# A change to a kernel

A Trainium2 kernel in Tile. Each change is traced through the code before it is run; then its result is given, and at the end why.

## The inputs

From the reference program:

~~~python
D_MODEL = 2048
BATCH = 1
SEQ = 512
DEPTH = 2
GRID_W = 64
CTX_LEN = 256
D_MIX = D_MODEL
MLA_V = 128
MLA_NOPE = 128
MLA_ROPE = 64
MLA_W = D_MIX // 2
MLA_HEADS = MLA_W // MLA_V
MLA_Q_RANK = 512
MLA_KV_RANK = 256
MLA_SCALE = (MLA_NOPE + MLA_ROPE) ** -0.5
MLA_QB = 128
LRU_W = D_MIX // 4
LRU_BLOCKS = 8
LRU_BW = LRU_W // LRU_BLOCKS
LRU_CONV = 4
LRU_C = 8.0
RET_HEADS = 4
RET_DH = 128
RET_W = RET_HEADS * RET_DH
RET_CHUNK = 128
RET_K_SCALE = RET_DH ** -0.5
ROPE_BASE = 10000.0
LN_EPS = 1e-5
RMS_EPS = 1e-6
ALPHA = (2 * DEPTH) ** 0.25
BETA = (8 * DEPTH) ** -0.25
SPLITS = (MLA_Q_RANK, MLA_KV_RANK, MLA_ROPE, MLA_W,
          LRU_W, LRU_W,
          RET_W, RET_W, RET_W, RET_W)
MIX_IN = sum(SPLITS)
kernel_name = 'hybrid_mla_rglru_retention_dit'
_drawn_inputs = setup_inputs
def setup_inputs(seed: int = 0) -> dict:
    key = jax.random.key(seed)
    ks = jax.random.split(key, 22)
    f32 = jnp.float32
    nrm = lambda k, shape, s: jax.random.normal(k, shape, f32) * s
    L = DEPTH
    u = jax.random.uniform(ks[17], (L, 2, LRU_W), f32, 0.9, 0.999)
    a0 = u ** (1.0 / LRU_C)
    lru_lambda = jnp.log(a0) - jnp.log1p(-a0)
    gamma0 = 1.0 - 2.0 ** (-5.0 - jnp.arange(RET_HEADS, dtype=f32))
    ret_decay = jnp.log(gamma0) - jnp.log1p(-gamma0) + nrm(ks[18], (L, 2, RET_HEADS), 0.05)
    return {
        'x': nrm(ks[0], (BATCH, SEQ, D_MODEL), 1.0),
        'c': nrm(ks[1], (BATCH, D_MODEL), 1.0),
        'ctx': nrm(ks[2], (BATCH, CTX_LEN, D_MODEL), 1.0),
        'c_ctx': nrm(ks[3], (D_MODEL,), 1.0),
        'w_ada': nrm(ks[4], (L, D_MODEL, 3 * D_MODEL), 0.5 * D_MODEL ** -0.5),
        'b_ada': nrm(ks[5], (L, 3 * D_MODEL), 0.02),
        'w_in': nrm(ks[6], (L, D_MODEL, MIX_IN), D_MODEL ** -0.5),
        'mla_q_norm_g': 1.0 + nrm(ks[7], (L, MLA_Q_RANK), 0.02),
        'mla_kv_norm_g': 1.0 + nrm(ks[8], (L, MLA_KV_RANK), 0.02),
        'mla_w_uq': nrm(ks[9], (L, MLA_Q_RANK, MLA_HEADS * (MLA_NOPE + MLA_ROPE)), MLA_Q_RANK ** -0.5),
        'mla_w_ukv': nrm(ks[10], (L, MLA_KV_RANK, MLA_HEADS * (MLA_NOPE + MLA_V)), MLA_KV_RANK ** -0.5),
        'lru_conv_w': nrm(ks[11], (L, LRU_CONV, LRU_W), LRU_CONV ** -0.5),
        'lru_conv_b': nrm(ks[12], (L, LRU_W), 0.02),
        'lru_w_r': nrm(ks[13], (L, 2, LRU_BLOCKS, LRU_BW, LRU_BW), LRU_BW ** -0.5),
        'lru_b_r': nrm(ks[14], (L, 2, LRU_W), 0.02),
        'lru_w_i': nrm(ks[15], (L, 2, LRU_BLOCKS, LRU_BW, LRU_BW), LRU_BW ** -0.5),
        'lru_b_i': nrm(ks[16], (L, 2, LRU_W), 0.02),
        'lru_lambda': lru_lambda,
        'ret_decay': ret_decay,
        'w_out': nrm(ks[19], (L, D_MIX, D_MODEL), BETA * D_MIX ** -0.5),
        'ln_g': 1.0 + nrm(ks[20], (L, D_MODEL), 0.02),
        'ln_b': nrm(ks[21], (L, D_MODEL), 0.02),
    }
def setup_inputs(seed=0):
    import zlib
    import numpy as np
    out = dict(_drawn_inputs(seed))
    spreads = {}
    factors = {'ctx': 3.165,
     'b_ada': 3.589,
     'mla_q_norm_g': 8.0,
     'mla_kv_norm_g': 8.0,
     'mla_w_uq': 8.0,
     'mla_w_ukv': 3.19,
     'lru_conv_b': 5.293,
     'lru_w_r': 3.268,
     'lru_b_r': 21.718,
     'lru_b_i': 8.0,
     'ret_decay': 21.992}
    for name, (base, spread) in spreads.items():
        noise = np.random.default_rng([zlib.crc32(name.encode()), seed]).standard_normal(out[name].shape)
        drawn = base * np.exp(spread * noise) if base else spread * noise
        out[name] = __import__('jax').numpy.asarray(drawn.astype(out[name].dtype))
    for name, factor in factors.items():
        out[name] = (out[name] * factor).astype(out[name].dtype)
    return out
~~~

## The kernel

This version passes the check below. Parts that the changes do not touch are left out, as marked.

~~~python
import math
from contextlib import ExitStack
import numpy as np
import concourse.bacc as bacc
import concourse.bass as bass
import concourse.tile as tile
from concourse import bass_utils, mybir
from concourse._compat import with_exitstack
F32 = mybir.dt.float32
F32R = mybir.dt.float32r
AF = mybir.ActivationFunctionType
OP = mybir.AluOpType
AX = mybir.AxisListType
P = 128
D = 2048
NK = D // P
DEPTH = 2
T_LAT = 512
T_CTX = 256
GRID_W = 64
ALPHA = (2 * DEPTH) ** 0.25
LN_EPS = 1e-5
RMS_EPS = 1e-6
MLA_SCALE = (128 + 64) ** -0.5
RET_SCALE = 128 ** -0.5
ROPE_BASE = 10000.0
# ... lines 27 to 38 stand in the diff
OFF = {"l": 0, "c": 512}
YORD = [8, 9, 10, 11, 12, 13, 14, 15, 0, 1, 2, 3, 4, 5, 6, 7]
PAR = {}
_n = 0
for _k, _w in (("b_ada", 48), ("conv_w", 16), ("conv_b", 4), ("b_r", 8), ("b_i", 8), ("lam", 8),
               ("dec", 8), ("qg", 4), ("kvg", 2), ("ln_g", 16), ("ln_b", 16)):
    PAR[_k] = (_n, _w)
    _n += _w
NPAR = _n
RET_PERM = np.array([(m // 32) * 64 + b * 32 + m % 32
# ... lines 49 to 64 left out
def mcols(kind, j):
    c = COL0[kind]
    if kind in ("ret_q", "ret_k"):
        return c + j * P + RET_PERM
    return c + j * P + np.arange(P)
@with_exitstack
def hybrid_kernel(ctx: ExitStack, tc: tile.TileContext, a, out_l):
    nc = tc.nc
    ep = ctx.enter_context
    cst = ep(tc.tile_pool(name="cst", bufs=1))
    wst = ep(tc.tile_pool(name="wst", bufs=3))
    whl = ep(tc.tile_pool(name="whl", bufs=5))
    adp = ep(tc.tile_pool(name="adp", bufs=3))
    bigp = ep(tc.tile_pool(name="bigp", bufs=2))
    lp = ep(tc.tile_pool(name="lp", bufs=48))
    cp = ep(tc.tile_pool(name="cp", bufs=50))
    smp = ep(tc.tile_pool(name="smp", bufs=2))
# ... lines 82 to 85 left out
    def nm(s):
        return f"{s}_{next(names)}"
    def LT(dt=F32):
        return lp.tile([P, 512], dt, name=nm("L"), tag="L")
    def CT(dt=F32):
        return cp.tile([P, 256], dt, name=nm("C"), tag="C")
    def ST(s, dt=F32):
        return LT(dt) if s == "l" else CT(dt)
    def BIG():
        return bigp.tile([P, 1552], F32, name=nm("big"), tag="big")
    def SM(w, tag, bufs=2):
        return smp.tile([P, w], F32, name=nm(tag), tag=tag, bufs=bufs)
# ... lines 98 to 128 left out
    V = Engine(nc.vector, 0.07, 0.00104)
# ... lines 130 to 132 left out
    def fetch(o, i):
        nc.sync.dma_start(o, i)
        dma_free[0] = max(dma_free[0], clk[0]) + elems(o) * 512 / 360e3
        ready[key(o)] = dma_free[0] + 2.2
    act = S.activation
    tt = V.tensor_tensor
    ts = V.tensor_scalar
    stt = V.scalar_tensor_tensor
    def copyA(o, i):
        act(o, i, AF.Copy)
# ... lines 143 to 147 left out
    def PA():
        return psum(psA, 1024, "A")
    def PB():
        return psum(psB, 512, "B")
    def pe_note(o, ins, dur):
        t = max([clk[0], 0.0 if key(o) in ready else touch.get(key(o), 0.0)]
                + [ready.get(key(v), 0.0) for v in ins])
        clk[0] = t + dur
        ready[key(o)] = clk[0] + 0.2
        for v in ins:
            touch[key(v)] = max(touch.get(key(v), 0.0), clk[0])
    def mm(o, w, r, **kw):
        n = r.shape[-1]
        full = r.dtype == F32
        pe_note(o, (w, r), max(n, 32) * (4 if full else 1) / 2400 / (4 if full and w.shape[-1] <= 32 else 1))
        nc.tensor.matmul(o, w, r, **kw)
    def transpose(o, i, k=P):
        pe_note(o, (i,), 0.11)
        nc.tensor.transpose(o, i, ident[0:k, 0:k])
# ... lines 167 to 170 left out
        tt(lo, src, hi.bitcast(F32), op=OP.subtract)
# ... lines 172 to 175 left out
        yield [r[s][0] for s in srcs]
# ... lines 177 to 179 left out
    class Weights:
        def __init__(self, srcs, packed):
            self.srcs, self.packed, self.n, self.st, self.hl, self.depth = srcs, packed, 0, {}, {}, 5
        def load(self, i):
            if i < len(self.srcs) and i not in self.st:
                st = wst.tile([P, 1024], F32, name=nm("ws"), tag="ws")
                fetch(st, self.srcs[i])
                self.st[i] = st
        def high(self, i):
            if i < 2 * len(self.srcs) and i not in self.hl:
                self.load(i // 2)
                hi = whl.tile([P, 512], F32R, name=nm("wh"), tag="wh")
                lo = whl.tile([P, 512], F32R, name=nm("wl"), tag="wl", bufs=4)
# ... lines 193 to 200 left out
        def low(self, i):
            if i in self.hl and self.hl[i][2] is not None:
                hi, lo, src = self.hl[i]
# ... lines 204 to 210 left out
        def part(self, t, n):
            return t.rearrange("p (k n c) -> p k n c", n=2, c=64)[:, :, n]
# ... lines 213 to 233 left out
    def spawn(g, alone=False, behind=None):
        bg.append([g, clk[0], alone, behind])
    def defer(d, f):
        later.append((clk[0] + d, f))
# ... lines 238 to 245 left out
    def resume(lst, t):
        try:
            t[1] = when(next(t[0]))
        except StopIteration:
# ... lines 250 to 252 left out
    def step():
        while later and later[0][0] <= clk[0]:
            later.pop(0)[1]()
        if agenda:
            agenda[0].go(False)
            if agenda[0].done():
                agenda.pop()
        for t in list(bg[:1 if any(t[2] for t in bg[:2]) else 2]):
            for _ in range(4):
                if t in bg and t[1] <= clk[0] and max(V.free, S.free) - clk[0] < (t[3] or SLACK[4 if busy[0] else 0]):
                    resume(bg, t)
        for t in list(lanes):
            if t[1] <= clk[0] and V.free - clk[0] < SLACK[3 if busy[0] else 2 if any(b[2] for b in bg) else 1]:
                resume(lanes, t)
# ... lines 267 to 272 stand in the diff
            step()
    def mm3(pss, wa, wb, xs, first, last, pause=None):
        for ps, (xh, xl) in zip(pss, xs):
            mm(ps, wa, xh, start=first, stop=False)
            mm(ps, wa, xl, start=False, stop=False)
        if pause:
            pause()
        for ps, (xh, xl) in zip(pss, xs):
            mm(ps, wb, xh, start=False, stop=last)
    ident = cst.tile([P, P], F32, name="ident")
    fetch(ident, a["ident"])
    cvec = cst.tile([P, NK, 2], F32, name="cvec")
    fetch(cvec, a["cc"])
    par = cst.tile([P, DEPTH, NPAR], F32, name="par")
    fetch(par, a["par"])
    ones = cst.tile([P, P], F32, name="ones")
    V.memset(ones, 1.0 / P)
    one32 = cst.tile([P, 32], F32, name="one32")
    V.memset(one32, 1.0)
    cond = LT().rearrange("p (k c) -> p k c", c=32)
    V.memset(cond, 0.0)
    cond2 = cst.tile([P, NK, 2], F32, name="cond2")
    act(cond2, cvec, AF.Silu)
    V.tensor_copy(cond[:, :, 0:2], cond2)
    lns = cst.tile([P, 1], F32, name="lns")
    V.memset(lns, math.log(RET_SCALE))
    tiny = cst.tile([P, 1], F32, name="tiny")
    V.memset(tiny, 1e-35)
    ada = [cst.tile([P, 48, 2], F32, name=f"ada{l}") for l in range(DEPTH)]
    GB = [cst.tile([P, 2, 2, NK], F32, name=f"gb{l}") for l in range(DEPTH)]
    spt = cst.tile([P, 16 * DEPTH], F32, name="spt")
    def pv(l, k, i, n=1):
        o = PAR[k][0] + i
        return par[:, l, o:o + n]
    class Ada:
# ... lines 308 to 311 left out
        def load(self, i, slot):
            while self.nl < min(i, len(self.todo)):
                self.before.pop(self.nl, int)()
                cbs, n, q = self.todo[self.nl]
                w = slot()
                fetch(w, a["wada"][cbs[n], :, q * 512:(q + 1) * 512])
                self.w[self.nl] = w
                self.nl += 1
        def steps(self, slot, ahead):
            cbs = self.todo[self.n][0]
            bank = PB()
            ps, pt = bank[:, 0:256], bank[:, 256:512]
            for n in range(len(cbs)):
                for q in range(0, 8, 2):
                    self.then.pop(self.n, int)()
                    self.load(self.n + ahead, slot)
                    for g in range(4):
                        w = self.w[self.n + g // 2]
                        mm(ps[32 * g:32 * g + 32, n * 256:n * 256 + 256], cond[:, 2 * q + g, :],
                           w[:, (g % 2) * 256:(g % 2) * 256 + 256], start=(q == 0), stop=(q == 6),
                           tile_position=(0, 32 * g))
                    for _ in range(2):
# ... lines 334 to 344 stand in the diff
            for n, cb in enumerate(cbs):
                v = pt[:, n * 256:n * 256 + 256].rearrange("p (k g r) -> p k r g", k=2, g=4)[:, :, 0:2, :]
                o = ada[0][:, 2 * cb:2 * cb + 2, :]
                V.tensor_reduce(o, v, axis=AX.X, op=OP.add)
                tt(o, o, pv(0, "b_ada", 2 * cb, 2).unsqueeze(2).to_broadcast([P, 2, 2]), op=OP.add)
    def ada_rest(blocks):
        todo = [(i, k) for i in range(len(blocks)) for k in range(NK)]
        w = {}
        def load(n):
            if n < len(todo):
                i, k = todo[n]
                w[n] = adp.tile([P, 512], F32, name=nm("aw"), tag="aw")
                fetch(w[n], a["wadb"][i, k])
        for n in range(3):
            load(n)
        yield w[0]
        for i, (l, b) in enumerate(blocks):
            cs = 1 if l == DEPTH - 1 and b >= 8 else 2
            acc = [adp.tile([P, 512], F32, name=nm("acc"), tag=f"acc{c}", bufs=1) for c in range(cs)]
            for k in range(NK):
                n = i * NK + k
                for c in range(cs):
                    sc = cond2[:, k, c:c + 1]
                    if k == 0:
                        ts(acc[c], w[n], sc, None, op0=OP.mult)
                    else:
                        stt(acc[c], w[n], sc, acc[c], op0=OP.mult, op1=OP.add)
                    yield 0
                del w[n]
                load(n + 3)
# ... lines 375 to 378 left out
            ps = PB()
# ... lines 380 to 395 left out
            bias = pv(l, "b_ada", 4 * b, 4).rearrange("p (h t) -> p h t", h=2)
            for c in range(cs):
                tt(o[:, :, :, c], ps[:, 0:2 * n].rearrange("p (t c h r) -> p c h t r", t=2, c=cs, h=2)[:, c, :, :, 0],
                   bias, op=OP.add)
# ... lines 400 to 423 left out
    def softplus_neg():
# ... lines 425 to 429 left out
        tt(e3, v, q3, op=OP.min)
        act(e, e, AF.Exp)
        yield e
        ts(s, e, 2.0, None, op0=OP.add)
        V.reciprocal(s, s)
        tt(s, s, e, op=OP.mult)
        tt(r, s, s, op=OP.mult)
        V.memset(acc, 2.0 / 19)
        yield r
        for k in range(8, -1, -1):
            tt(acc, acc, r, op=OP.mult)
            ts(acc, acc, 2.0 / (2 * k + 1), None, op0=OP.add)
            yield acc
        tt(acc, acc, s, op=OP.mult)
        ts(q, q, 0.0, None, op0=OP.max)
        tt(spt, q, acc, op=OP.add)
    def rsq(v, w):
        r, t = SM(w, "rsq_r"), SM(w, "rsq_t")
        act(t, v, AF.Sqrt)
        yield t
        V.reciprocal(r, t)
        tt(t, r, r, op=OP.mult)
        tt(t, t, v, op=OP.mult)
        ts(t, t, -0.5, 1.5, op0=OP.mult, op1=OP.add)
        tt(r, r, t, op=OP.mult)
        return r
    def fold(src, T):
        n = T // P
        ps = PB()
        for t in range(n):
            transpose(ps[:, t * P:(t + 1) * P], src[:, t * P:(t + 1) * P])
        o = SM(n, "fold")
        V.tensor_reduce(o, ps[:, :T].rearrange("p (t f) -> p t f", f=P), axis=AX.X, op=OP.add)
        return o
    def spread(col, n):
        ps = PB()
        for t in range(n):
            transpose(ps[:, t * P:(t + 1) * P], col[:, t:t + 1].to_broadcast([P, P]))
        return ps
    class Stat:
        def __init__(self, T, parts):
            self.T = T
            self.s, self.sd, self.qd, self.sq = (v[:, 0:T] for v in parts)
# ... lines 473 to 485 stand in the diff
                return
            G.tensor_tensor(self.sd, self.sd, z, op=OP.add)
            if j > 1:
                tt(self.qd, self.qd, self.sq, op=OP.add)
            act(self.sq, z, AF.Square)
            if j == NK - 1:
                tt(self.qd, self.qd, self.sq, op=OP.add)
        def finish(self, eps):
            n = self.T // P
            yield self.sd, self.qd
            s = fold(self.sd, self.T)
            q = fold(self.qd, self.T)
            mu, v, t = SM(n, "st_mu"), SM(n, "st_v"), SM(n, "st_t")
            ts(mu, s, 1.0 / D, None, op0=OP.mult)
            tt(t, mu, mu, op=OP.mult)
            ts(v, q, 1.0 / D, eps, op0=OP.mult, op1=OP.add)
            tt(v, v, t, op=OP.subtract)
            r = yield from rsq(v, n)
# ... lines 504 to 508 left out
            copyA(self.r, pr[:, :self.T])
            copyA(self.m, pm[:, :self.T])
            give(2)
            yield self.m
        def norm(self, z, pool=True):
            tt(z, z, self.r, op=OP.mult)
            (G if pool else V).tensor_tensor(z, z, self.m, op=OP.subtract)
    def dram(name, n, w, dt=F32):
        return [dr.tile([P, w], dt, name=f"{name}{i}", tag=f"{name}{i}") for i in range(n)]
    res = {s: dram(f"res_{s}", NK, NT[s]) for s in "lc"}
    yd = {(s, k): dram(f"y{k}_{s}", NK, NT[s]) for s in "lc" for k in "hl"}
    gd = {s: dram(f"g_{s}", 8, NT[s]) for s in "lc"}
    def store(o, i, d=2.0):
        defer(max(ready.get(key(i), 0.0) - clk[0], 0.0) + 0.2, lambda: nc.sync.dma_start(o, i))
    def spill_y(i, s, yh, yl):
        store(yd[s, "h"][i], yh.bitcast(F32))
        store(yd[s, "l"][i], yl.bitcast(F32))
    x = {}
    def xget(s, k):
        while (s, k) not in x:
            clk[0] += 0.5
            step()
        return x[s, k]
# ... lines 532 to 538 stand in the diff
        tt(xl, xm, xh.bitcast(F32), op=OP.subtract)
        x[s, j] = (xh, xl)
    OUT = [[(m, "lc" if m >= LATE else "l") for m in range(NK)] + [(m, "c") for m in range(LATE)],
           [(m, "l") for m in (*range(NK), *range(NK - SPLIT, NK))]]
    wsrc, packed = [], set()
    for l in range(DEPTH):
        wsrc += [a["wing"][l, j] for j in range(8)]
        tiles = iter(range(len(mtiles(l))))
        for kind, _ in mtiles(l):
            if kind == "mla_kr":
                packed.add(len(wsrc))
                wsrc += [a["wkr"][l]]
            else:
                i = next(tiles)
                wsrc += [a[f"win{l}"][i, b] for b in range(2)]
        wsrc += [a["wmla"][l, i] for i in range(10)]
        wsrc += [a["wout"][l, m, b] for m, _ in OUT[l] for b in range(2)]
    W = Weights(wsrc, packed)
    def project(xs, segs):
        ps = PA()
        o = {s: ps[:, OFF[s]:OFF[s] + NT[s]] for s in segs}
        for b in range(4):
            wh, wl = W.get()
            for kk in range(4):
                k = 4 * b + kk
                c = slice(kk * P, (kk + 1) * P)
                mm3([o[s] for s in segs], wh[:, c], wl[:, c], [xs(s, k) for s in segs], k == 0, k == NK - 1, step)
                step()
        return o
    def project_packed(xs, segs):
        ps = PA()
        o = {s: ps[:, OFF[s]:OFF[s] + NT[s]] for s in segs}
        for k in range(NK):
# ... lines 572 to 593 left out
        tt(sh, sh, cs[1], op=OP.mult)
        yield sw, sh
        tt(raw, sw, sh, op=OP.add)
# ... lines 597 to 602 left out
    def psplit(src, s):
        hl = pair(s)
# ... lines 605 to 607 left out
    def lru_pad(pss, b, scale=None):
# ... lines 609 to 617 left out
    def lru(l, j, pad, gate, segs):
        st = LT()
# ... lines 620 to 766 left out
    def ret_head(l, h, q, k, v, gate, segs):
# ... lines 768 to 770 left out
        T = yield from ret_decay(l, h)
        while not ("ok" in q and "ok" in k and "ok" in v):
            yield 0.6
        for s in segs:
# ... lines 775 to 825 left out
            st, mv = SM(nq * 6, "bst"), SM(nq * 2, "bmv")
# ... lines 827 to 851 left out
    def rms(l, gname, raw, out):
        n = len(raw)
        for s in raw[0]:
            b = BIG()
            acc, sq = b[:, 0:NT[s]], b[:, 512:512 + NT[s]]
# ... lines 857 to 893 left out
    class Attention:
# ... lines 895 to 908 left out
        def after(self, t, g, urgent=False):
# ... lines 910 to 996 left out
        def turn(self):
# ... lines 998 to 1005 left out
        def fill(self):
            self.project(*self.steps.pop(0))
# ... lines 1008 to 1021 left out
    class Unit:
# ... lines 1023 to 1066 left out
        def turn(self, kp):
# ... lines 1068 to 1077 left out
        def parts(self):
# ... lines 1079 to 1098 left out
        def gated(self, po):
            y = CT()
            hc = slice(self.hf * 256, (self.hf + 1) * 256)
# ... lines 1102 to 1107 left out
            copyA(yh[:, hc], y)
            yield yh
            tt(yl[:, hc], y, yh[:, hc].bitcast(F32), op=OP.subtract)
# ... lines 1111 to 1115 left out
    def y_load(s, i, y):
        yh, yl = pair(s)
        fetch(yh.bitcast(F32), yd[s, "h"][i])
        fetch(yl.bitcast(F32), yd[s, "l"][i])
        y[i] = (yh, yl)
    def yget(y, i):
        while i not in y:
# ... lines 1123 to 1125 left out
    def out_proj(l, y, stats):
        zs = {s: [] for s in stats}
        held = []
        def xs(s, k):
            if k == 2 and held:
                stats[held[0][0]].add(0, held.pop(0)[1])
            return yget(y[s], YORD[k])
        last = l == DEPTH - 1
        def finish():
            ms = range(NK - SPLIT, NK)
            z = [z for _, z in zs["l"]] + [ST("l") for _ in ms]
# ... lines 1137 to 1159 stand in the diff
            ps = project(xs, segs)
            for s in segs:
                i = 0 if s == "l" else 1
                stt(z[s], ps[s], ada[l][:, 32 + m, i:i + 1], z[s], op0=OP.mult, op1=OP.add)
                zs[s].append((m, z[s]))
                if len(zs[s]) == 1:
# ... lines 1166 to 1171 stand in the diff
        yield from stat.finish(LN_EPS / ALPHA ** 2)
        last = l == DEPTH - 1
        while not last and ("gb", l + 1) not in done:
            yield 0.5
# ... lines 1176 to 1182 stand in the diff
                yield z
                if not last:
                    h[m - 1] = x_high(l + 1, s, m - 1, z)
# ... lines 1186 to 1192 stand in the diff
                yield
    ep(tc.manual_schedule())
    AD = Ada([(b,) for b in (8, 9, 10, 11, 0, 12, 1, 13, 2, 14, 3, 15, 4, 5, 6, 7)])
    z0 = {"l": [], "c": []}
    def tokens(j2):
        for j in (2 * j2, 2 * j2 + 1):
            for s, src in (("l", a["xT"]), ("c", a["cT"])):
                z = ST(s)
                fetch(z, src[j])
                z0[s].append(z)
    for j in range(1, 8):
# ... lines 1204 to 1214 stand in the diff
        ps = PB()
        mm(ps[:, :NT[s]], ones, z0[s][0], start=True, stop=True)
        copyA(shift[s], ps[:, :NT[s]])
    sums = PB()
    squares = {s: [ST(s) for _ in range(4)] for s in "lc"}
    def center(j2):
        for j in (2 * j2, 2 * j2 + 1):
            for s in "lc":
                z = z0[s][j]
                tt(z, z, shift[s], op=OP.subtract)
                act(squares[s][j % 4], z, AF.Square)
    def add_up(j2):
        for j in (2 * j2, 2 * j2 + 1):
            for i, s in enumerate("lc"):
                for n, v in enumerate((z0[s][j], squares[s][j % 4])):
                    g = 64 * i + 32 * n
                    mm(sums[g:g + 32, :NT[s]], one32, v, start=j == 0, stop=j == NK - 1, tile_position=(0, g),
                       skip_group_check=True)
    rstd, rmean = {}, {}
    def statistics():
        sd = LT()
        V.memset(sd[64:128, 256:512], 0.0)
        copyA(sd[0:64], sums[0:64])
        copyA(sd[64:128, 0:256], sums[64:128, 0:256])
        yield
        yield
        yield
# ... lines 1242 to 1248 stand in the diff
            n = c.stop - c.start
            ts(mu[:, c], tot[:, 0:n, 2 * i], 1.0 / (D * 32), None, op0=OP.mult)
            ts(v[:, c], tot[:, 0:n, 2 * i + 1], 1.0 / (D * 32), LN_EPS, op0=OP.mult, op1=OP.add)
        tt(t, mu, mu, op=OP.mult)
        tt(v, v, t, op=OP.subtract)
        yield
        r = yield from rsq(v, 6)
        tt(mu, mu, r, op=OP.mult)
        yield
        for dst, col in ((rstd, r), (rmean, mu)):
            dst["l"] = LT()
            bc = spread(col[:, 0:4], 4)
            yield
            yield
            copyA(dst["l"], bc)
            yield
            yield
        bc = PB()
        for t in range(4):
            transpose(bc[:, t * P:(t + 1) * P], (r, mu)[t // 2][:, 4 + t % 2:5 + t % 2].to_broadcast([P, P]))
        yield
        for n, dst in enumerate((rstd, rmean)):
            dst["c"] = CT()
            copyA(dst["c"], bc[:, 256 * n:256 * n + 256])
        yield
    def group_psum():
# ... lines 1275 to 1281 stand in the diff
        for s, k in ks:
            xt[s, k] = pair(s)
            act(xt[s, k][0], z0[s][k], AF.Identity, scale=GB[0][:, "lc".index(s), 0, k:k + 1])
        for s, k in ks:
            stt(xt[s, k][1], z0[s][k], GB[0][:, "lc".index(s), 0, k:k + 1], xt[s, k][0].bitcast(F32),
                op0=OP.mult, op1=OP.subtract)
    def whole(j2):
        b_block(2 * j2, 2)
        ks = [(s, k) for k in (2 * j2, 2 * j2 + 1) for s in "lc"]
        for s, k in ks:
            z = z0[s][k]
            tt(z, z, rstd[s], op=OP.mult)
            tt(z, z, rmean[s], op=OP.subtract)
            yield
        h = []
        for s, k in ks:
            i = "lc".index(s)
            xm, (xh, xl) = ST(s), pair(s)
            act(xm, z0[s][k], AF.Identity, scale=GB[0][:, i, 0, k:k + 1], bias=GB[0][:, i, 1, k:k + 1])
            copyA(xh, xm)
            h.append((xm, xh, xl))
            yield
# ... lines 1304 to 1310 stand in the diff
            wh, wl = W.get()
            for j in range(4):
                c = slice(j * P, (j + 1) * P)
                v = {s: xs(s, k) for s in segs}
                for s in segs:
                    st_ = k == 0 and (s == "l" or j % 2 == 0)
                    mm(xps[j][s], wh[:, c], v[s][0], start=st_, stop=False, skip_group_check=True)
                    mm(xps[j][s], wh[:, c], v[s][1], start=False, stop=False, skip_group_check=True)
                pause()
                for s in segs:
                    mm(xps[j][s], wl[:, c], v[s][0], start=False, stop=k == NK - 1, skip_group_check=True)
                pause()
                step()
    def chain(*gs):
        for g in gs:
            yield from g
    def calls(*fs):
        for f in fs:
            f()
            yield
    center(0)
# ... lines 1332 to 1359 stand in the diff
        cv = cols.rearrange("p (k c) -> p k c", c=32)
        V.memset(cols, 0.0)
        for n in range(2):
            V.tensor_copy(cv[:, :, 2 * n:2 * n + 2], GB[0][:, :, n, :].rearrange("p i k -> p k i"))
        w = {}
        def load(k):
            w[k] = LT()
            fetch(w[k], a["wing"][0, k // 2, :, k % 2 * 512:k % 2 * 512 + 512])
        for k in range(4):
            load(k)
        yield cols
        yield from take(1)
        ps = PB()
        for q in range(4):
            yield [w[4 * q + g] for g in range(4)]
            for g in range(4):
                k = 4 * q + g
                mm(ps[32 * g:32 * g + 32, :], cv[:, k, :], w.pop(k), start=q == 0, stop=q == 3, tile_position=(0, 32 * g))
            if q < 3:
                for g in range(4):
                    load(4 * q + 4 + g)
        yield ps
        ev = LT()
        copyA(ev, ps)
        yield ev
        pt = PB()
        for j in range(4):
# ... lines 1387 to 1393 stand in the diff
        for j in range(4):
            for i, s in enumerate("lc"):
                z = pads[j][:, PAD[s] + 2:PAD[s] + 2 + NT[s]]
                stt(z, rmean[s], o[:, j, i:i + 1], z, op0=OP.mult, op1=OP.add)
                act(z, z, AF.Identity, bias=o[:, j, 2 + i:3 + i])
            yield pads[j]
    pads0 = []
    for j in range(4):
        if j % 2 == 0:
            b = BIG()
        if j == 2:
            for _ in chain(vec, whole(7)):
                pass
        pads0.append(b[:, 776 * (j % 2):776 * (j % 2) + 776])
        lru_pad(xps[j], pads0[j], rstd)
    for k in range(NK):
        for s in "lc":
            if k >= KEEP[s]:
                store(res[s][k], z0[s][k], 0)
    spawn(fix_pads(pads0), True)
    spawn(softplus_neg(), True)
    lanes.append([ada_rest([(0, 8 + b) for b in range(4)] + [(1, b) for b in range(12)]), 0.0])
    for l in range(DEPTH):
        last = l == DEPTH - 1
        qsegs = "l" if last else "lc"
# ... lines 1419 to 1424 left out
        for j in range(4):
            gates.append({})
            if l == 0:
                spawn(lru(l, j, pads[j], gates[j], qsegs), True)
# ... lines 1429 to 1479 left out
        at = Attention(l, qn, kvn, kr, cs2, qsegs, y["l"])
# ... lines 1481 to 1506 left out
        stats = {"l": Stat(T_LAT, [b0[:, 0:512], b0[:, 512:1024], b0[:, 1024:1536], b1[:, 0:512]])}
# ... lines 1508 to 1513 left out
def rope_table(dim):
    rows = T_LAT // GRID_W
# ... lines 1516 to 1524 left out
def host_arrays(x, c, ctx, c_ctx, w_ada, b_ada, w_in, mla_q_norm_g, mla_kv_norm_g, mla_w_uq, mla_w_ukv,
# ... lines 1526 to 1528 left out
    cont = np.ascontiguousarray
    def vec(v):
        v = np.asarray(v)
        return v.reshape(L, -1, P).transpose(2, 0, 1)
    A = {}
    A["xT"] = cont(np.asarray(x)[0].T.reshape(NK, P, T_LAT))
    A["cT"] = cont(np.asarray(ctx)[0].T.reshape(NK, P, T_CTX))
    A["cc"] = cont(np.stack([np.asarray(c)[0].reshape(NK, P), np.asarray(c_ctx).reshape(NK, P)], -1).transpose(1, 0, 2))
    dec = np.broadcast_to(np.asarray(ret_decay).reshape(L, 8)[None], (P, L, 8))
    parts = {"b_ada": vec(b_ada), "conv_w": vec(lru_conv_w), "conv_b": vec(lru_conv_b), "b_r": vec(lru_b_r),
             "b_i": np.roll(vec(lru_b_i), 64, 0), "lam": vec(lru_lambda), "dec": dec, "qg": vec(mla_q_norm_g),
             "kvg": vec(mla_kv_norm_g), "ln_g": vec(ln_g), "ln_b": vec(ln_b)}
    A["par"] = cont(np.concatenate([parts[k] for k in PAR], axis=2))
    w_ada = np.asarray(w_ada)
    A["wada"] = cont(w_ada[0, :, :4096].reshape(NK, P, 16, 256).transpose(2, 1, 0, 3)).reshape(16, P, NK * 256)
    wb = w_ada.reshape(L, NK, P, 12, 512).transpose(0, 3, 1, 2, 4)
    A["wadb"] = cont(np.concatenate([wb[0, 8:], wb[1]]))
    w_in = np.asarray(w_in)
    g = np.stack([w_in[l][:, COL0[k]:COL0[k] + 512] for l, k in enumerate(("lru_x", "lru_g"))])
    A["wing"] = cont(g.reshape(L, 8, 2, P, 512).transpose(0, 1, 3, 2, 4)).reshape(L, 8, P, 1024)
    A["wkr"] = cont(w_in[:, :, COL0["mla_kr"]:COL0["mla_kr"] + 64].reshape(L, NK, P, 64).transpose(0, 2, 1, 3)
                    ).reshape(L, P, 1024)
    for l in range(L):
        w = np.stack([w_in[l][:, mcols(*m)] for m in mtiles(l) if m[0] != 'mla_kr'])
        w = w.reshape(-1, 2, 8, P, P).transpose(0, 1, 3, 2, 4)
        A[f"win{l}"] = cont(w).reshape(-1, 2, P, 1024)
    gw = np.stack([np.asarray(lru_w_r), np.asarray(lru_w_i)], 2).reshape(L, 2, 2, 4, 2, 64, 64)
    gw = gw.transpose(0, 3, 4, 5, 1, 2, 6)
    gw = np.stack([gw[:, :, 0], gw[:, :, 1, :, :, ::-1]], 3).reshape(L, 4, 64, 512)
    A["gw"] = cont(np.concatenate([gw, gw], 2))
    uq = np.asarray(mla_w_uq).reshape(L, 4, P, 4, 2, 192)
    ukv = np.asarray(mla_w_ukv).reshape(L, 2, P, 4, 2, 256)
    qn = uq[..., :128].transpose(0, 3, 4, 2, 1, 5).reshape(L, 4, 2, P, 512)
    qr = uq[..., 128:].transpose(0, 3, 2, 1, 4, 5).reshape(L, 4, 1, P, 512)
    kn = ukv[..., :128].transpose(0, 3, 2, 4, 1, 5).reshape(L, 4, 1, P, 512)
    v = ukv[..., 128:].transpose(0, 3, 2, 1, 4, 5).reshape(L, 4, 1, P, 512)
    m = np.concatenate([kn, qr, qn, v], 2).reshape(L, 10, 2, P, 512)
# ... lines 1566 to 1571 stand in the diff
    A["rope"] = cont(np.stack([np.stack(ret), np.stack(mla)]))
    A["xtab"] = cont((np.arange(TX)[None, :] - np.arange(P)[:, None] - 640).astype(np.float32))
    return A
# ... lines 1575 to 1581 stand in the diff
    return nc
def kernel(**inputs):
    arrays = host_arrays(**inputs)
# ... lines 1585 to 1588 stand in the diff
~~~

## The check

Each version is built for the chip and then run in the instruction-level simulator with its race detector on. The run must end, and the outputs must be finite and agree with the reference within bounds. A version can fail by a data race, a semaphore race, a deadlock, NaN or inf, wrong values, a read of memory that it has not written, or a refusal by the build. The simulator fills memory that was never written with NaN and refuses most reads of bytes that still belong to an earlier tile. Tile gives a tile its slot at its first write; tiles of one tag take their slots in the order in which the code first writes them, while other ready work may be reordered; a deadlock over slots is found when the kernel is built. The race detector takes semaphore waits and drains, with what follows from them, as order. Queue order serves between TensorE's matmuls and transposes, except in the row-tile case below; on another engine it does not order a compute instruction's write after an earlier compute instruction's read, whatever the distance. It also counts as data races, when nothing orders them, two engines on one PSUM bank and 32-partition quadrant, reads included; two matmuls from different row tiles of one tiling mode into one bank and quadrant; and two Pool instructions in which different Q7 cores both read or both write the same 16 partitions, the cores being counted from each operand's start partition. A wait on an engine's compute instruction covers its earlier compute instructions. Most reads of SBUF or PSUM bytes last written under another tensor's name are refused, padding included.

## Change 1, to the kernel above

~~~diff
--- before.py
+++ after.py
@@ -27,12 +27,12 @@
 TX = 1408
 LATE = 8
 EARLY = (5, 6)
-SPLIT = 5
+SPLIT = 7
 POOL = (1, 3, 4, 6, 7)
 SLACK = [1.9, 0.3, -0.3, -0.5, 2.5]
-RING = (16, 16, 16, 14, 10, 8, 8, 8)
+RING = (15, 15, 15, 15, 13, 10, 8, 8)
 KEEP = {"l": 10, "c": 4}
-WHOLE = {3: (0,), 4: (1,), 5: (2, 3), 6: (4,), 7: (5, 6)}
+WHOLE = {3: (0, 1), 4: (2,), 5: (3,), 6: (4,), 7: (5, 6)}
 RANK = (2, 1, 0, 3)
 ROOM = 1.8
 NT = {"l": T_LAT, "c": T_CTX}
@@ -267,6 +267,12 @@
     def flush():
         while later:
             later.pop(0)[1]()
+    def run(g):
+        while True:
+            try:
+                next(g)
+            except StopIteration as e:
+                return e.value
     def drain():
         while bg:
             clk[0] += 0.5
@@ -334,11 +340,12 @@
                         self.w.pop(self.n)
                         self.n += 1
                     self.load(self.n + ahead, slot)
-                    yield 0
+            yield 0
+            yield 0
             ev = LT()[:, 0:256]
             copyA(ev, ps)
-            for _ in range(3):
-                yield 3
+            yield 3
+            yield 3
             for k in range(2 * len(cbs)):
                 transpose(pt[:, k * P:(k + 1) * P], ev[:, k * P:(k + 1) * P])
             yield 0
@@ -473,13 +480,14 @@
             self.r, self.m = self.s, self.sq
         def part(self, c):
             return Stat(c.stop - c.start, [v[:, c] for v in (self.s, self.sd, self.qd, self.sq)])
-        def add(self, j, z):
+        def add(self, j, z, shifted=False):
             T = self.T
             if j == 0:
                 ps = PB()
                 mm(ps[:, :T], ones, z, start=True, stop=True)
                 copyA(self.s, ps[:, :T])
-            tt(z, z, self.s, op=OP.subtract)
+            if not shifted:
+                tt(z, z, self.s, op=OP.subtract)
             if j == 0:
                 G.tensor_copy(self.sd, z)
                 act(self.qd, z, AF.Square)
@@ -532,7 +540,10 @@
     def x_high(l, s, j, z):
         i = 0 if s == "l" else 1
         xm, (xh, xl) = ST(s), pair(s)
-        ts(xm, z, GB[l][:, i, 0, j:j + 1], GB[l][:, i, 1, j:j + 1], op0=OP.mult, op1=OP.add)
+        if l > 0:
+            act(xm, z, AF.Identity, scale=GB[l][:, i, 0, j:j + 1], bias=GB[l][:, i, 1, j:j + 1])
+        else:
+            ts(xm, z, GB[l][:, i, 0, j:j + 1], GB[l][:, i, 1, j:j + 1], op0=OP.mult, op1=OP.add)
         copyA(xh, xm)
         return xm, xh, xl
     def x_low(s, j, xm, xh, xl):
@@ -1137,23 +1148,119 @@
             for m in ms:
                 fetch(z[m], res["l"][m])
             halved.update(v.tensor.name for v in (*z, stats["l"].sd, stats["l"].sq))
-            for c in (slice(0, T_CTX), slice(T_CTX, T_LAT)):
-                stat = stats["l"].part(c)
+            parts = [stats["l"].part(c) for c in (slice(0, T_CTX), slice(T_CTX, T_LAT))]
+            for n, stat in enumerate(parts):
+                c = (slice(0, T_CTX), slice(T_CTX, T_LAT))[n]
                 for m in ms:
                     ps = PA()[:, c]
                     for k in range(NK):
                         if k % 4 == 0:
                             wh, wl = W.get()
+                        if n == 0 and k == 10:
+                            tt(z[m], z[m], stats["l"].s, op=OP.subtract)
                         w = slice(k % 4 * P, k % 4 * P + P)
                         yh, yl = y["l"][YORD[k]]
                         mm3([ps], wh[:, w], wl[:, w], [(yh[:, c], yl[:, c])], k == 0, k == NK - 1)
                         step()
                     stt(z[m][:, c], ps, ada[l][:, 32 + m, 0:1], z[m][:, c], op0=OP.mult, op1=OP.add)
-                    stat.add(m, z[m][:, c])
-                spawn(norm_task(l, "l", [v[:, c] for v in z], stat, c), False, 4.0)
+                    if n == 0 or m < NK - 1:
+                        stat.add(m, z[m][:, c], True)
+                    if n == 1 and m < NK - 1:
+                        scaled(m, z[m])
+                    if n == 1 and m == NK - 2:
+                        tt(stat.qd, stat.qd, stat.sq, op=OP.add)
+                if n == 0:
+                    spawn(norm_task(l, "l", [v[:, c] for v in z], stat, c), False, 4.0)
+            close(l, z, parts[1], zg)
+        zg = {}
+        def scaled(m, z):
+            zg[m] = CT()
+            act(zg[m], z[:, T_CTX:], AF.Copy, scale=pv(l, "ln_g", m))
+        def close(l, z, stat, zg):
+            zl = z[NK - 1][:, T_CTX:]
+            n = stat.T // P
+            act(stat.sq, zl, AF.Square)
+            scaled(NK - 1, z[NK - 1])
+            free = [v for t in (PA(),) for v in (t[:, 0:512], t[:, 512:1024])] + [PB() for _ in range(3)]
+            st = PB()
+            units = [(t, q) for q in range(4) for t in range(n)]
+            bank = {}
+            def fill(u):
+                t, q = u
+                if not free:
+                    p = PA()
+                    free.extend((p[:, 0:512], p[:, 512:1024]))
+                bank[u] = free.pop(0)
+                for j in range(4):
+                    i = zg[4 * q + j][:, t * P:(t + 1) * P]
+                    pe_note(bank[u], (i,), 0.11)
+                    nc.tensor.matmul(bank[u][:, j * P:(j + 1) * P], i, ident, is_transpose=True, start=j == 0,
+                                     stop=False, skip_group_check=True)
+            def total(q, v, first):
+                for t in range(n):
+                    mm(st[:, 2 * t + q:2 * t + q + 1], v[:, t * P:(t + 1) * P], one32[:, 0:1],
+                       start=first and q == 0 and t == 0, stop=not first, skip_group_check=True)
+            total(0, stat.sd, True)
+            total(1, stat.qd, True)
+            fill(units[0])
+            fill(units[1])
+            total(0, zl, False)
+            fill(units[2])
+            total(1, stat.sq, False)
+            for u in units[3:5]:
+                fill(u)
+            mv = SM(2 * n, "mv", 1).rearrange("p (t q) -> p t q", q=2)
+            v, t_ = SM(n, "st_v"), SM(n, "st_t")
+            sv = st[:, 0:2 * n].rearrange("p (t q) -> p t q", q=2)
+            ts(mv[:, :, 0], sv[:, :, 0], -1.0 / D, None, op0=OP.mult)
+            ts(v, sv[:, :, 1], 1.0 / D, LN_EPS / ALPHA ** 2, op0=OP.mult, op1=OP.add)
+            tt(t_, mv[:, :, 0], mv[:, :, 0], op=OP.mult)
+            tt(v, v, t_, op=OP.subtract)
+            r = run(rsq(v, n))
+            tt(mv[:, :, 1], v, r, op=OP.mult)
+            hl = smp.tile([P, n, 2, 3], F32R, name=nm("hl"), tag="hl", bufs=1)
+            V.tensor_copy(hl[:, :, :, 0:2], mv.unsqueeze(3).to_broadcast([P, n, 2, 2]))
+            tt(hl[:, :, :, 2], mv, hl[:, :, :, 0].bitcast(F32), op=OP.subtract)
+            p = PA()
+            rows = p[0:6, 0:n * P]
+            free.append(p[:, 512:1024])
+            fill(units[5])
+            lhs = CT(F32R)[0:6]
+            for t in range(n):
+                transpose(rows[:, t * P:(t + 1) * P], hl[:, t].rearrange("p q h -> p (q h)").bitcast(F32))
+            V.tensor_copy(lhs, rows)
+            for i, u in enumerate(units):
+                if u not in bank:
+                    fill(u)
+                t, q = u
+                for c in range(2):
+                    mm(bank[u][:, c * 256:c * 256 + 256], lhs[:, t * P:(t + 1) * P], gbr[2 * q + c],
+                       start=False, stop=c == 1, skip_group_check=True)
+                o = LT()
+                if i % 2:
+                    act(o, bank[u], AF.Identity, scale=r[:, t:t + 1])
+                else:
+                    ts(o, bank[u], r[:, t:t + 1], None, op0=OP.mult)
+                nc.sync.dma_start(out_l[1].rearrange("(t p c) -> t p c", p=P, c=D)[t][:, q * 512:q * 512 + 512], o)
+        gbr = []
+        def norm_rows():
+            sel = CT()[0:6]
+            fetch(sel[:, 0:2], a["sel"])
+            for i in range(8):
+                w, h, lo = CT()[0:6], CT(F32R)[0:6], CT()[0:6]
+                fetch(w, a["lnrow"][:, i * 256:i * 256 + 256])
+                yield w
+                copyA(h, w)
+                tt(lo, w, h.bitcast(F32), op=OP.subtract)
+                ts(lo, lo, sel[:, 1:2], None, op0=OP.mult)
+                gbr.append(CT(F32R)[0:6])
+                stt(gbr[-1], h.bitcast(F32), sel[:, 0:1], lo, op0=OP.mult, op1=OP.add)
+                yield 1
         for m, segs in OUT[l]:
             if last and m == NK - SPLIT:
                 return finish()
+            if last and m == 2:
+                spawn(norm_rows())
             z = {s: ST(s) for s in segs}
             for s in segs:
                 fetch(z[s], res[s][m])
@@ -1166,6 +1273,11 @@
                     held.append((s, z[s]))
                 else:
                     stats[s].add(len(zs[s]) - 1, z[s])
+                if last:
+                    for n, v in zs[s][:-1] if len(zs[s]) == 2 else zs[s][-1:] if len(zs[s]) > 2 else ():
+                        scaled(n, v)
+                    if len(zs[s]) == 2:
+                        scaled(m, z[s])
                 if len(zs[s]) == NK:
                     spawn(norm_task(l, s, [z for _, z in sorted(zs[s], key=lambda t: t[0])], stats[s]), s == "l")
     def norm_task(l, s, zs, stat, c=slice(0, T_LAT)):
@@ -1176,7 +1288,7 @@
         h = {}
         for m in range(NK + 2):
             if m < NK:
-                stat.norm(zs[m], not last or m % 8 in POOL)
+                stat.norm(zs[m], last and m % 8 in POOL)
                 yield
             if 0 < m <= NK:
                 z = zs[m - 1]
@@ -1186,7 +1298,7 @@
                 if last or s == "l":
                     o = z if last else ST(s)
                     act(o, z, AF.Identity, bias=pv(l, "ln_b", m - 1), scale=pv(l, "ln_g", m - 1))
-                    store(out_l[m - 1][:, c] if last else res[s][m - 1], o, 0 if last else 2)
+                    store(out_l[0].rearrange("(m p t) -> m p t", m=NK, p=P)[m - 1] if last else res[s][m - 1], o, 0 if last else 2)
             if m > 1 and not last:
                 yield h[m - 2][1]
                 x_low(s, m - 2, *h.pop(m - 2))
@@ -1204,11 +1316,22 @@
         AD.before[4 * j + 4] = lambda j=j: tokens(j)
         AD.then[4 * j + 4] = lambda j=j: (center(j), add_up(j - 1))
     AD.then[36] = lambda: add_up(7)
+    spare, turn = [], iter(range(10 ** 9))
+    def slot():
+        n = next(turn) % 5
+        if n == 0:
+            return adp.tile([P, 512], F32, name=nm("aw"), tag="aw")
+        if n != 2:
+            return LT()
+        if not spare:
+            b = BIG()
+            spare.extend(b[:, 512 * i:512 * i + 512] for i in range(3))
+        return spare.pop(0)
     tokens(0)
-    AD.load(8, LT)
+    AD.load(8, slot)
     W.load(0)
     W.depth = 2
-    AD.load(16, LT)
+    AD.load(15, slot)
     shift = {}
     for s in "lc":
         shift[s] = ST(s)
@@ -1242,7 +1365,7 @@
         ps = PB()
         for t in range(4):
             transpose(ps[:, t * P:(t + 1) * P], sd[:, t * P:(t + 1) * P])
-        tot = SM(16, "tot", 1).rearrange("p (t q) -> p t q", q=4)
+        tot = CT()[:, 0:16].rearrange("p (t q) -> p t q", q=4)
         V.tensor_reduce(tot, ps.rearrange("p (t q r) -> p t q r", q=4, r=32), axis=AX.X, op=OP.add)
         mu, v, t = SM(6, "st_mu6", 1), SM(6, "st_v6", 1), SM(6, "st_t6", 1)
         for i, c in enumerate((slice(0, 4), slice(4, 6))):
@@ -1275,7 +1398,7 @@
         pl_, pc_ = [PA(), PA()], [PB(), PB()]
         return [{"l": pl_[j // 2][:, (j % 2) * 512:(j % 2) * 512 + 512],
                  "c": pc_[j // 2][:, (j % 2) * 256:(j % 2) * 256 + 256]} for j in range(4)]
-    xt = {}
+    xt, kept = {}, []
     def scaled(j2):
         g_block(2 * j2, 2)
         ks = [(s, k) for k in (2 * j2, 2 * j2 + 1) for s in "lc"]
@@ -1304,7 +1427,7 @@
         for (s, k), v in zip(ks, h):
             x_low(s, k, *v)
             if k < KEEP[s]:
-                store(res[s][k], z0[s][k], 0)
+                kept.append((s, k))
             yield
     def group(xps, j2, segs, xs=xget, pause=lambda: None):
         for k in (2 * j2, 2 * j2 + 1):
@@ -1332,28 +1455,33 @@
     for n in range(2):
         W.high(n)
         W.low(n)
-    for _ in AD.steps(LT, 16):
+    for _ in AD.steps(slot, 15):
         pass
     scaled(0)
     xps = group_psum()
     for i in range(8):
         W.depth = (2, 3)[i] if i < 2 else 5
-        st = [AD.steps(LT, RING[i]) for _ in range(1 if i == 7 else 2)]
+        st = [AD.steps(slot, RING[i]) for _ in range(1 if i == 7 else 2)]
         if i == 0:
             work = chain(st[0], calls(lambda: scaled(1)), st[1])
-        elif i == 2:
-            work = chain(statistics(), *st)
         else:
             work = chain(*st)
+        also = statistics() if i == 2 else iter(())
+        out = kept[:]
+        del kept[:]
         if 0 < i < 7:
             scaled(i + 1)
         vec = chain(*[whole(j) for j in WHOLE.get(i, ())])
         def pause():
             next(work, None)
-            for _ in range(1 + (i == 5)):
+            next(also, None)
+            if out:
+                s, k = out.pop(0)
+                nc.sync.dma_start(res[s][k], z0[s][k])
+            for _ in range(1 + (i in (3, 7))):
                 next(vec, None)
         group(xps, i, "lc", lambda s, k: xt[s, k], pause)
-        for _ in work if i == 7 else chain(work, vec):
+        for _ in chain(work, also) if i == 7 else chain(work, also, vec):
             pass
     def fix_pads(pads):
         cols = LT()
@@ -1387,7 +1515,7 @@
             transpose(pt[:, j * P:(j + 1) * P], ev[:, j * P:(j + 1) * P])
         give(1)
         yield pt
-        o = SM(16, "fix", 1).rearrange("p (j r) -> p j r", j=4)
+        o = CT()[:, 0:16].rearrange("p (j r) -> p j r", j=4)
         V.tensor_reduce(o, pt.rearrange("p (j g r) -> p j r g", j=4, g=4)[:, :, 0:4, :], axis=AX.X, op=OP.add)
         ts(o[:, :, 0:2], o[:, :, 0:2], -1.0, None, op0=OP.mult)
         yield o
@@ -1566,6 +1694,8 @@
     A["wmla"] = cont(m.transpose(0, 1, 3, 2, 4)).reshape(L, 10, P, 1024)
     A["wout"] = cont(np.asarray(w_out).reshape(L, NK, P, NK, P)[:, YORD]
                      .reshape(L, 2, 8, P, NK, P).transpose(0, 4, 1, 3, 2, 5)).reshape(L, NK, 2, P, 1024)
+    A["lnrow"] = cont(np.repeat(np.stack([np.asarray(ln_g)[-1], np.asarray(ln_b)[-1]]), 3, 0))
+    A["sel"] = np.array([[1, 0], [0, 1], [1, 0]] * 2, np.float32)
     A["ident"] = np.eye(P, dtype=np.float32)
     ret = [t[RET_PERM] for t in rope_table(128)]
     mla = [np.concatenate([t, t], 0) for t in rope_table(64)]
@@ -1575,7 +1705,7 @@
 def build(arrays):
     nc = bacc.Bacc("TRN2", target_bir_lowering=False, num_devices=1)
     a = {k: nc.dram_tensor(k, v.shape, mybir.dt.from_np(v.dtype), kind="ExternalInput").ap() for k, v in arrays.items()}
-    o = nc.dram_tensor("out", (NK, P, T_LAT), F32, kind="ExternalOutput").ap()
+    o = nc.dram_tensor("out", (2, D * T_CTX), F32, kind="ExternalOutput").ap()
     with tile.TileContext(nc) as tc:
         hybrid_kernel(tc, a, o)
     nc.finalize()
@@ -1585,4 +1715,4 @@
     nc = build(arrays)
     res = bass_utils.run_bass_kernel_spmd(nc, [arrays], core_ids=[0])
     o = np.asarray(res.results[0]["out"])
-    return np.ascontiguousarray(o.reshape(D, T_LAT).T)[None]
+    return np.ascontiguousarray(np.concatenate([o[0].reshape(D, T_CTX).T, o[1].reshape(T_CTX, D)]))[None]
~~~

### Trace

1. The diff, in its order.
   - Constants: `SPLIT` 5→7, `RING` starts at 15, `WHOLE` moves layer-0 normalisation earlier.
   - `run` drives a generator. In `Ada.steps` the yields leave the `q` loop.
   - `Stat.add` gains `shifted`. `x_high` uses ScalarE for l > 0.
   - `finish` shifts z at k == 10, and the second token half goes to `close`. `scaled` writes `zg` (tag C), `norm_rows` writes `gbr` (tag C), and `close` uses PA, PB, "mv", "hl" and LT.
   - `norm_task` changes its Pool choice and output address. `slot()` spreads ada weights over "aw", BIG thirds and LT.
   - `tot` and `fix` move to C. Stores of `res` go through `kept`. `statistics` runs beside `work`.
   - Host: `lnrow`, `sel`, an output of (2, 524288), and its reassembly.

2. Is every ada block ready for its reader? The block order is 8,9,10,11,0,12,1,13,2,14,3,15,4,5,6,7. The first steps finish index 0, and group i finishes 2i+1 and 2i+2, up to 15 at i=7. At i=3, `whole(0)` and `whole(1)` need blocks 0 and 1, indices 4 and 6, done in groups 1 and 2. At i=4, block 2 is index 8 from group 3. At i=5, block 3 is index 10. At i=7, blocks 5 and 6 are indices 13 and 14 from group 6. `scaled(i+1)` needs index 5 at i=3, 7 at i=4, 11 at i=6; each is done a group earlier.

3. Does `slot()` overcommit? Turns with n=0 go to "aw" (3 buffers), n=2 to a BIG third, the rest to LT. A window of 15 holds 3 "aw", 3 thirds and 9 LT. BIG tiles cover turns (2,7,12), (17,22,27), (32,37,42). At turn 32 the oldest live turn is 18, so the first BIG is read out and two buffers suffice. The last turn is 127; group 7 consumes the final block before `pads0` takes BIG. Only fetched thirds are read.

4. L occupancy of 48. At i=3: z0 16, x 8, xt 8, cond 1, rstd and rmean 2, ada 9, xm 2, ev 1 = 47. At i=4 the kept stores free four z0: 12+12+8+3+8+2+1 = 46. At i=5: 10+16+8+3+6+2+1 = 46. At i=6: 8+20+8+3+5+2+1 = 47. At i=7 the first `next(work)` emits all ada matmuls of the last block, as no yield is left in the `q` loop, so x 28, z0 6, xt 4, 3 and xm fit. C at i=7: 12+28+4+2+2 = 48 of 50. The small C tile `tot` arises at i=2, when C is far emptier.

5. Are any `kept` stores lost? `whole(0)` and `whole(1)` leave 8 entries, sent over the 16 pauses of i=4. `whole(4)` at i=6 leaves k=8,9 for "l", sent at i=7. Later calls have k ≥ 10 and are stored by the closing loop. The direct DMA reads z0 after its normalisation, so Tile orders it.

6. PB banks at i=2: the accumulators hold two and `sums` one until `copyA(sd...)`. If psB has four, as `close` implies (its declaration is left out), two then remain: one for the ada `bank`, one for statistics. Each side holds one at a time, since `bc` is copied before the next `spread`. No cycle closes. `add_up(7)` fires at n=36, within i=1, so the sums are complete.

7. The shift. Tiles m=9..15 are shifted once, full width, at `if n == 0 and k == 10`, before the stt; then `add(..., True)`. Does the part-0 norm, which overwrites `s[:, 0:256]` through `self.r`, spoil a later shift? It is spawned after all seven shifts, and n=1 never reads `s`. Tile 0 is shifted at k == 2 of the next projection, and `scaled(0)` waits for len 2. All 16 `zg` are thus made from shifted values. The weights: `OUT` lists 9..15 twice, giving 14 × 4 gets, which matches two halves of seven.

8. Square sums in half 1: after m=14, `sq` is z14² and `qd` runs through 13; the extra tt adds it. `close` then writes z15² into `stat.sq` and totals it, and totals `zl`. Each square and value counts once.

9. PSUM in `close`. `st`: the first matmul starts and clears the bank's bits; the other three columns have clear bits and are overwritten; the later totals add. Each unit bank: transpose j=0 starts, j=1..3 meet clear bits and overwrite. The Trainium skill's PSUM page says an fp32 transpose set the bits, so the two F32R matmuls with `start=False` add. Narrow transposes would not, but these are fp32 throughout.

10. Banks: one PA gives units 0 and 1, three PB give 2–4, `st` is the fourth PB. The second PA holds `rows` and unit 5, in different banks. Unit 6 opens a third PA, which takes the first one's slot after units 0 and 1 are read at i=0 and 1; unit 7 takes its other half. Could part-0 `finish` still hold PBs? Seven projections of 16 `step()` calls stand between its spawn and `close`. `finish` yields only a few times; its scheduling gates are partly modelled time, so this is probable, not proven. `norm_rows`, spawned at m=2 with 17 yields, has still longer to fill `gbr`.

11. Algebra: the lhs rows are (−μh, −μh, −μl, σh, σh, σl), and the gbr rows after `sel` are (gh, gl, gh, bh, bl, bh). The sum is −μg + σb up to lo·lo. With zg and the factor r this gives (z−μ)g r + b, as σ = v·r. Unit (t,q) with `gbr[2*q+c]` covers columns 512q+256c. Shapes: hl[:, t] is [128,6], its transpose [6,128], and K=6 matches gbr. Rounded F32R tiles are all engine-written under their own names.

12. Space and the last slots: 32 y tiles and 16 z fill L, as before. `o = LT()` needs a freed y or z tile; the last projection precedes it and does not depend on it. C needs 16 + 8 + temporaries + lhs. smp loses two 64-byte tiles and gains 16 and 48 bytes. `act(..., AF.Copy, scale=<[P,1]>)` is new; the skill lets scale be a per-partition pointer, while this builder's Copy handling is not printed.

13. Output: half 0 writes [m][p][t] of 16×128×256, and the host reshapes to (2048,256) and transposes. Half 1 writes (t p) rows of 2048, reshaped to (256,2048). Both are 524288 elements and cover every element. Half-0 normalisation touches columns 0:256 of z, while `scaled` reads 256:512.

14. Weighing: no certain fault stands. The riskiest access is the accumulation onto transposed PSUM data, closed by `start=j == 0` with fp32 transposes. Residual risks are the Copy scale, slots in unprinted regions, and the timing of spawned tasks. The forecast is a pass.

Verdict before the run: it passes the check (chance of passing: 80 in 100).

### Result

The version passed the check. It also gave the right result on a Trainium2 chip.

## Why change 1 passed

A near version deadlocked:

~~~text
DeadlockException: Deadlock detected!
Tile big_136_784 (needed by I-785, InstDMACopy from kernel.py::134) is waiting for a slot of tag 'big' of pool 'bigp' (bufs=2); all of that tag's slots are held by big_106_581, big_129_711.
If the tiles on a line above must be live at the same time, raise bufs= for their tag or give some of them another tag.
  line 1717, in kernel: nc = build(arrays)
  line 1711, in build: with tile.TileContext(nc) as tc:
~~~

From that version to this one:

~~~diff
--- before.py
+++ after.py
@@ -31,5 +31,5 @@
 POOL = (1, 3, 4, 6, 7)
 SLACK = [1.9, 0.3, -0.3, -0.5, 2.5]
-RING = (15, 15, 15, 15, 15, 12, 10, 10)
+RING = (15, 15, 15, 15, 13, 10, 8, 8)
 KEEP = {"l": 10, "c": 4}
 WHOLE = {3: (0, 1), 4: (2,), 5: (3,), 6: (4,), 7: (5, 6)}
@@ -1320,9 +1320,7 @@
     def slot():
         n = next(turn) % 5
-        if n % 2 == 0 and n < 4:
-            if n == 0:
-                return adp.tile([P, 512], F32, name=nm("aw"), tag="aw")
-            return LT()
-        if n == 4:
+        if n == 0:
+            return adp.tile([P, 512], F32, name=nm("aw"), tag="aw")
+        if n != 2:
             return LT()
         if not spare:
~~~

The easiest break was holding adaLN weight tiles in two `big` slots while a 15-deep window runs ahead. In this version only `n == 2` takes a third of a BIG, so turns 2, 7, 12 share one tile, 17, 22, 27 the next, and 32 opens the third. `fetch` for turn 32 is issued once 18 weight tiles have been consumed, so turn 12 has been read and a slot is free.

The near version sent both n = 1 and n = 3 to BIG. Its tiles cover turns 1, 3, 6, then 8, 11, 13, and 16 opens a third. With 15 ahead, turn 16 is requested after 2 tiles are consumed, while turns 3 and 6 still hold the first BIG. The message shows this kind of shortage: a DMA for `big_136_784`, with both slots held by `big_106_581` and `big_129_711`.

A late slot alone only delays. The cycle likely closes because later fetches on `nc.sync` queue behind the waiting one while TensorE work ahead of the releasing reader depends on them, through the order in which tiles of tag `L` take their slots. Which turn the message names is not printed. The rule of slots and build-time detection comes from the check and the message.

The PSUM seeding in `close` holds because the transposes are fp32 and only `start=j == 0` clears bits.

The trace in hindsight. Step 3 decided it: it spread the turns over the pools and showed that two BIG slots suffice when turn 32 opens the third BIG tile; the same test at the near version's turn 16 fails. It did not consider the cycle through the sync queue.

Step 10 is false in "17 yields": `norm_rows` yields twice in each of 8 rounds, so 16. Its conclusion stands.

The pass settles the doubts over `AF.Copy` with a [P,1] scale, over left-out slot use, and over the timing of spawned tasks in step 10. Step 6 assumed four psB buffers, and step 10 two psA buffers; both declarations are left out.

To carry over. When a prefetch ring packs several loads into one pool tile, find the turn that opens each new tile and check that the last part of the tile whose slot it takes has been read by then; under `tc.manual_schedule()`, as here, a blocked DMA also holds up later fetches on its queue.
